# A change to a kernel

A Trainium2 kernel in Tile. Each change is traced through the code before it is run; then its result is given, and at the end why.

## The inputs

From the reference program:

~~~python
D_MODEL = 1024
BATCH = 1
SEQ = 512
DEPTH = 2
CTX_LEN = 256
GRID_W = 64
N_EVEN = (DEPTH + 1) // 2
N_ODD = DEPTH // 2
EPS = 1e-6
MLA_HEADS = 8
QK_NOPE = 64
QK_ROPE = 32
QK_HEAD = QK_NOPE + QK_ROPE
V_HEAD = 64
Q_LORA = 384
KV_LORA = 256
ROPE_BASE = 10000.0
Q_BLOCK = 128
FNET_GROUPS = 4
FNET_GROUP_W = 128
FNET_W = FNET_GROUPS * FNET_GROUP_W
CONF_GROUPS = 4
CONF_W = 512
CONF_WIDTH = 31
SC_W = 512
SC_WIDTH = 3
D_FF = -(-8 * D_MODEL // (3 * 256)) * 256
EVEN_KV_END = Q_LORA + KV_LORA + QK_ROPE
EVEN_IN = EVEN_KV_END + FNET_W
EVEN_MIX = MLA_HEADS * V_HEAD + FNET_W
ODD_IN = 2 * CONF_W + 3 * SC_W
ODD_MIX = CONF_W + SC_W
kernel_name = 'hybrid_mla_fnet_conformer_shortconv_dit'
_drawn_inputs = setup_inputs
def setup_inputs(seed: int = 0) -> dict:
    key = jax.random.key(seed)
    keys = iter(jax.random.split(key, 40))
    def normal(shape, scale):
        return jax.random.normal(next(keys), shape, jnp.float32) * scale
    def gain(shape):
        return 1.0 + 0.05 * jax.random.normal(next(keys), shape, jnp.float32)
    E, O, L, D = N_EVEN, N_ODD, DEPTH, D_MODEL
    return {
        'x': normal((BATCH, SEQ, D), 1.0),
        'c': normal((BATCH, D), 1.0),
        'ctx': normal((BATCH, CTX_LEN, D), 1.0),
        'c_ctx': normal((D,), 1.0),
        'ada_w': normal((L, D, 6 * D), 0.5 * D ** -0.5),
        'ada_b': normal((L, 6 * D), 0.02),
        'norm1_g': gain((L, D)),
        'norm2_g': gain((L, D)),
        'ffn_w1': normal((L, D, D_FF), D ** -0.5),
        'ffn_w3': normal((L, D, D_FF), D ** -0.5),
        'ffn_w2': normal((L, D_FF, D), D_FF ** -0.5),
        'a_w_in': normal((E, D, EVEN_IN), D ** -0.5),
        'a_q_ln_g': gain((E, Q_LORA)),
        'a_kv_ln_g': gain((E, KV_LORA)),
        'a_w_uq': normal((E, Q_LORA, MLA_HEADS, QK_HEAD), Q_LORA ** -0.5),
        'a_w_uk': normal((E, KV_LORA, MLA_HEADS, QK_NOPE), KV_LORA ** -0.5),
        'a_w_uv': normal((E, KV_LORA, MLA_HEADS, V_HEAD), KV_LORA ** -0.5),
        'a_q_norm_g': gain((E, QK_HEAD)),
        'a_k_norm_g': gain((E, QK_HEAD)),
        'a_w_out': normal((E, EVEN_MIX, D), EVEN_MIX ** -0.5),
        'b_w_in': normal((O, D, ODD_IN), D ** -0.5),
        'b_conf_dw': normal((O, CONF_WIDTH, CONF_W), CONF_WIDTH ** -0.5),
        'b_conf_dw_b': normal((O, CONF_W), 0.02),
        'b_conf_ln_g': gain((O, CONF_W)),
        'b_conf_ln_b': normal((O, CONF_W), 0.02),
        'b_sc_dw': normal((O, SC_WIDTH, SC_W), SC_WIDTH ** -0.5),
        'b_w_out': normal((O, ODD_MIX, D), ODD_MIX ** -0.5),
    }
def setup_inputs(seed=0):
    import zlib
    import numpy as np
    out = dict(_drawn_inputs(seed))
    spreads = {}
    factors = {'ctx': 7.054,
     'c_ctx': 2.785,
     'a_q_ln_g': 8.0,
     'a_kv_ln_g': 8.0,
     'a_w_uq': 3.09,
     'a_w_uk': 3.393,
     'a_q_norm_g': 8.0,
     'a_k_norm_g': 8.0,
     'b_conf_dw_b': 8.0,
     'b_conf_ln_g': 49.45,
     'b_conf_ln_b': 122.67,
     'norm2_g': 5.574}
    for name, (base, spread) in spreads.items():
        noise = np.random.default_rng([zlib.crc32(name.encode()), seed]).standard_normal(out[name].shape)
        drawn = base * np.exp(spread * noise) if base else spread * noise
        out[name] = jnp.asarray(drawn.astype(out[name].dtype))
    for name, factor in factors.items():
        out[name] = (out[name] * factor).astype(out[name].dtype)
    return out
~~~

## The kernel

This version passes the check below. Parts that the changes do not touch are left out, as marked.

~~~python
from contextlib import ExitStack
import numpy as np
import concourse.bass as bass
import concourse.tile as tile
from concourse import mybir
from concourse._compat import with_exitstack
F32 = mybir.dt.float32
F32R = mybir.dt.float32r
BF16 = mybir.dt.bfloat16
AF = mybir.ActivationFunctionType
ALU = mybir.AluOpType
AX = mybir.AxisListType
PSUM = bass.MemoryType.PSUM
P = 128
D = 1024
KT = 8
S = 512
HS = 256
CT = 256
NK = CT + S
NH = 8
DH = 96
FF = 22
EPS = 1e-6
SA1, PU, PEC, PEG, PES, RB, TB, AB = 12, 6, 0, 0, 0, 3, 4, 2
W2CHUNKS = ((0, 8), (8, 8), (16, 6))
_VEC = {}
_off = 0
for _n, _w in (
    ("ada_b", 96), ("norm1", 16), ("norm2", 16), ("qln", 3), ("kvln", 2), ("qg", 1), ("kg", 1),
    ("dw", 124), ("dwb", 4), ("lng", 4), ("lnb", 4), ("scdw", 12),
):
    _VEC[_n] = (_off, _w)
    _off += _w
NVEC = _off
@with_exitstack
def tile_dit(
    ctx: ExitStack, tc: tile.TileContext,
    xT, ctxT, cc, ccT, ada, adan, vecs, rows, rope, ident_in, dft128, dftc, dfts,
    w_in0, w_cq, w_uq, w_uk, w_uv, w_out0, w_in1, w_out1, w1, w3, w2, out,
):
    nc = tc.nc
    V, A, G, T = nc.vector, nc.scalar, nc.gpsimd, nc.tensor
    const = ctx.enter_context(tc.tile_pool(name="const", bufs=1))
    units = ctx.enter_context(tc.tile_pool(name="units", bufs=3))
    big = ctx.enter_context(tc.tile_pool(name="big", bufs=1))
    tmp = ctx.enter_context(tc.tile_pool(name="tmp", bufs=4))
    sm = ctx.enter_context(tc.tile_pool(name="sm", bufs=4))
    pp = ctx.enter_context(tc.tile_pool(name="pp", bufs=8, space=PSUM))
    uid = [0]
    def nm(base):
        uid[0] += 1
        return f"{base}_{uid[0]}"
    def ps(shape=(P, S)):
        return pp.tile([P, S], F32, tag="ps", name=nm("ps"))
    def t2k(n=S):
        return tmp.tile([P, n], F32, tag="t", bufs=TB, name=nm("t"))
    def slot(i, shape, dt=F32):
        return big.tile(shape, dt, tag=f"S{i}", name=nm(f"s{i}"))
    def f32(ap):
        return ap.bitcast(F32)
    def split(hi, lo, src, eng=None):
        A.copy(hi, src)
        (eng or V).tensor_sub(lo, src, f32(hi))
    def unit(src, n, lo_eng=None, parts=P):
        raw = units.tile([P, 1032], F32, tag="wraw", bufs=RB, name=nm("wraw"))
        hi = units.tile([P, 1032], F32R, tag="whi", name=nm("whi"))
        lo = units.tile([P, 1032], F32R, tag="wlo", name=nm("wlo"))
        nc.sync.dma_start(raw[:, :n], src)
        split(hi[:, :n], lo[:, :n], raw[:, :n], lo_eng)
        return hi, lo
    def mm3(o, wh, wl, ah, al, start, stop):
        T.matmul(o, wh, ah, start=start, stop=False)
        T.matmul(o, wh, al, start=False, stop=False)
        T.matmul(o, wl, ah, start=False, stop=stop)
    X = [const.tile([P, S], F32, name=f"x{k}") for k in range(KT)]
    for k in range(KT):
        nc.sync.dma_start(X[k], xT[k])
    scb = const.tile([P, D], F32, name="scb")
    nc.sync.dma_start(scb, cc[0:1, :].partition_broadcast(P))
    vec = const.tile([P, NVEC], F32, name="vec")
    nc.sync.dma_start(vec, vecs)
    ident = const.tile([P, P], F32, name="ident")
    nc.sync.dma_start(ident, ident_in)
    ones = const.tile([P, P], F32, name="ones")
    V.memset(ones, 1.0)
    nhalf = const.tile([P, 1], F32, name="nhalf")
    V.memset(nhalf, -0.5)
    A.activation(scb, scb, AF.Silu)
    sc2 = const.tile([P, KT, 2], F32, name="sc2")
    nc.sync.dma_start(sc2, ccT)
    A.activation(sc2, sc2, AF.Silu)
    def vc(name, i=0, n=1):
        o = _VEC[name][0]
        return vec[:, o + i:o + i + n]
    def rsqrt_small(dst, src, n):
        G.tensor_tensor(dst, src, nhalf.to_broadcast([P, n]), ALU.pow)
    def ada_tile(dst, src, scv, raw=None, pin=False):
        if raw is None:
            raw = units.tile([P, D], F32, tag="ada", bufs=AB, name=nm("ada"))
            nc.sync.dma_start(raw, src)
        i = V.tensor_tensor_reduce(raw, raw, scv, 1.0, 0.0, ALU.mult, ALU.add, accum_out=dst)
        if pin:
            tc.keep_in_program_order(i)
    mods = {}
    def ada_gp(l, key):
        if key in ("s1", "s2"):
            gp = const.tile([P, KT], F32, name=f"gp_{l}_{key}")
            mods[l, key, "gp"] = gp
            V.scalar_tensor_tensor(gp, mods[l, key][:, 1::2], 1.0, vc("norm1" if key == "s1" else "norm2", l * 8, 8),
                                   ALU.add, ALU.mult)
    def ada_pe(m, base, n, which, then):
        st = {}
        def job(j):
            raw = units.tile([P, D], F32, tag="ada", bufs=AB, name=nm("adan"))
            nc.sync.dma_start(raw, adan[base + j])
            if j % 4 == 0:
                st["p"] = ps()
            o = st["p"][:, 2 * (j % 4):2 * (j % 4) + 2]
            for k in range(KT):
                T.matmul(o, raw[:, k * P:(k + 1) * P], sc2[:, k, :], start=(k == 0), stop=(k == KT - 1))
            if j % 4 == 3:
                V.tensor_add(m[:, j - 3:j + 1], st["p"][:, which:8:2], vc("ada_b", base + j - 3, 4))
            if j == n - 1:
                then()
        return [(lambda j=j: job(j)) for j in range(n)]
    def ada_jobs(l, key, base, n, pin=True, pe=False):
        m = const.tile([P, n], F32, name=f"m_{l}_{key}")
        mods[l, key] = m
        if pe:
            return ada_pe(m, base, n, 0, lambda: ada_gp(l, key))
        jobs = []
        for j in range(n):
            def job(j=j):
                ada_tile(m[:, j:j + 1], ada[l * 48 + base + j], scb, pin=pin)
                if j == n - 1:
                    V.tensor_add(m, m, vc("ada_b", l * 48 + base, n))
                    ada_gp(l, key)
            jobs.append(job)
        return jobs
    bg = []
    def pump(n):
        for _ in range(min(n, len(bg))):
            bg.pop(0)()
    def rstd_1(stat_mms, n, count):
# ... lines 146 to 149 left out
        ms = sm.tile([P, 4], F32, tag="ms", name=nm("ms"))
        V.tensor_scalar(ms[:, :nt], st[:, 0:2 * nt:2], 1.0 / count, EPS, ALU.mult, ALU.add)
        r = sm.tile([P, 4], F32, tag="r", name=nm("r"))
        rsqrt_small(r[:, :nt], ms[:, :nt], nt)
        dg = t2k()
        V.tensor_tensor(
            dg[:, :n].rearrange("p (t c) -> p t c", c=P), ident.unsqueeze(1).to_broadcast([P, nt, P]),
            r[:, :nt].unsqueeze(2).to_broadcast([P, nt, P]), ALU.mult)
        return dg
    def rstd_2(dg, n):
        b = ps()
        T.matmul(b[:, :n], ones, dg[:, :n], start=True, stop=True)
        return b
    def acc_stats(acc):
        return lambda o, t: T.matmul(o, acc[:, t * P:(t + 1) * P], ones[:, 0:2], start=True, stop=True)
    def rb_copy(b, n):
        rb = tmp.tile([P, HS], F32, tag="rb", bufs=2, name=nm("rb"))
        A.copy(rb[:, :n], b[:, :n])
        return rb
    def norm_tile(xk, rb, gp, sh, hi, lo):
        n = xk.shape[-1]
        t = t2k()
        V.scalar_tensor_tensor(t[:, :n], xk, gp, rb, ALU.mult, ALU.mult)
        A.activation(hi, t[:, :n], AF.Identity, bias=sh)
        V.scalar_tensor_tensor(lo, t[:, :n], sh, f32(hi), ALU.add, ALU.subtract)
    def alloc_h():
        hh = [slot(0, [P, 4, S], F32R), slot(1, [P, 4, S], F32R)]
        hl = [slot(2, [P, 4, S], F32R), slot(3, [P, 4, S], F32R)]
        return (lambda k, a=0, b=S: hh[k // 4][:, k % 4, a:b]), (lambda k, a=0, b=S: hl[k // 4][:, k % 4, a:b])
    accs = {}
    HALF = ((0, HS), (HS, S))
    class Norm:
        def __init__(self, sq, gp, shcols):
            self.sq, self.gp, self.shcols, self.dg, self.h = sq, gp, shcols, {}, None
        def s1(self, i):
            a, b = HALF[i]
            self.dg[i] = rstd_1(acc_stats(accs[self.sq][:, a:b]), HS, D)
        def s2(self, i):
            if self.h is None:
                self.h = alloc_h()
            hh, hl = self.h
            a, b = HALF[i]
            rb = rb_copy(rstd_2(self.dg[i], HS), HS)
            for k in range(KT):
                norm_tile(X[k][:, a:b], rb, self.gp[:, k:k + 1], self.shcols(k), hh(k, a, b), hl(k, a, b))
    delayed = []
    def later(n, fn):
        delayed.append([n, fn])
    def tick():
        for d in list(delayed):
            d[0] -= 1
            if d[0] <= 0:
                delayed.remove(d)
                d[1]()
    def flush():
        while delayed:
            tick()
    def residual(m, psum, gcol, a, b, sq):
        V.scalar_tensor_tensor(X[m][:, a:b], psum, gcol, X[m][:, a:b], ALU.mult, ALU.add)
        if sq is None:
            return
        if m == 0:
            accs[sq] = tmp.tile([P, S], F32, tag="acc", bufs=1, name=nm("acc"))
            A.activation(accs[sq][:, a:b], X[m][:, a:b], AF.Square)
        else:
            s = t2k()
            A.activation(s[:, a:b], X[m][:, a:b], AF.Square)
            V.tensor_add(accs[sq][:, a:b], accs[sq][:, a:b], s[:, a:b])
    acc0 = tmp.tile([P, S], F32, tag="acc", bufs=1, name="acc0")
# ... lines 219 to 225 left out
    m0 = const.tile([P, 16], F32, name="m0")
    gp0 = const.tile([P, KT], F32, name="gp0")
    h_hi, h_lo = alloc_h()
    wkv = [slot(4 + i, [P, 3, 2, 288], F32R) for i in range(3)]
    wfn = [slot(7 + i, [P, 2, 2, S], F32R) for i in range(4)]
    def wkvt(k, hl, a, b):
        return wkv[k // 3][:, k % 3, hl, a:b]
    kv_ps, kr_ps, fn_ps = [], None, []
    for k in range(KT):
# ... lines 235 to 238 left out
        raw = units.tile([P, 1032], F32, tag="wraw", bufs=RB, name=nm("wraw"))
# ... lines 240 to 244 left out
        if k == 0:
            b = rstd_2(rstd_1(acc_stats(acc0), S, D), S)
            rb0 = tmp.tile([P, S], F32, tag="acc", bufs=1, name="rb0")
# ... lines 248 to 259 left out
    kr = const.tile([P, 6, 32], F32, name="kr")
    def kr_tok(p, t0, nt):
        kT = t2k()
        V.tensor_copy(kT[:32, :nt * P], p[:32, :nt * P])
        o = ps()
        for t in range(nt):
            T.transpose(o[:, t * 32:(t + 1) * 32], kT[:32, t * P:(t + 1) * P], ident[:32, :32])
        V.tensor_copy(kr[:, t0:t0 + nt, :].rearrange("p t c -> p (t c)"), o[:, :nt * 32])
    ckv_h = slot(9, [P, 2, NK], F32R)
    ckv_l = slot(10, [P, 2, NK], F32R)
    xf_h = slot(7, [P, 4, S], F32R)
    xf_l = slot(8, [P, 4, S], F32R)
    r_kv = sm.tile([P, 6], F32, tag="r_kv", bufs=1, name="r_kv")
    r_q = sm.tile([P, 4], F32, tag="r_q", bufs=1, name="r_q")
    def evac_lat(psums, n, hi, lo, c0, gname, r_dst, count):
        sqt = []
        for i, p in enumerate(psums):
            q = t2k()
            A.activation(q[:, :n], p[:, :n], AF.Square)
            sqt.append(q)
            g = vc(gname, i)
            A.activation(hi[:, i, c0:c0 + n], p[:, :n], AF.Identity, scale=g)
            V.scalar_tensor_tensor(lo[:, i, c0:c0 + n], p[:, :n], g, f32(hi[:, i, c0:c0 + n]), ALU.mult, ALU.subtract)
        def stats():
            nt = n // P
            st = ps()
            for t in range(nt):
                for i in range(len(psums)):
                    T.matmul(st[:, 2 * t:2 * t + 2], sqt[i][:, t * P:(t + 1) * P], ones[:, 0:2],
                             start=(i == 0), stop=(i == len(psums) - 1))
            ms = sm.tile([P, 4], F32, tag="ms", name=nm("ms"))
            V.tensor_scalar(ms[:, :nt], st[:, 0:2 * nt:2], 1.0 / count, EPS, ALU.mult, ALU.add)
            rsqrt_small(r_dst, ms[:, :nt], nt)
        return stats
# ... lines 294 to 296 left out
    rp = const.tile([P, 4, 32], F32, name="rp")
    nc.sync.dma_start(rp, rope)
    gq = const.tile([P, 192], F32, name="gq")
    nc.sync.dma_start(gq, rows.partition_broadcast(P))
    tabs = {}
    for nme, o in (("q", 0), ("k", 96)):
        g1t = const.tile([P, 4, 32], F32, name=f"tab1{nme}")
        g2t = const.tile([P, 4, 32], F32, name=f"tab2{nme}")
        def gb(a):
            return gq[:, o + a:o + a + 16].unsqueeze(1).to_broadcast([P, 4, 16])
# ... lines 307 to 310 left out
        tabs[nme] = (g1t, g2t)
    def weave(main, *fillers):
        n = len(main)
        done = [0] * len(fillers)
        for i, m in enumerate(main):
            m()
            for j, f in enumerate(fillers):
                upto = -(-(i + 1) * len(f) // n)
                while done[j] < upto:
                    f[done[j]]()
                    done[j] += 1
# ... lines 322 to 327 left out
    cm = const.tile([P, 16], F32, name="cm")
    cgp = const.tile([P, KT], F32, name="cgp")
    cst = {}
    def ctx_ada(k, s):
        def f():
            ada_tile(cm[:, 2 * k + s:2 * k + s + 1], ada[2 * k + s], sccb, pin=True)
            if (k, s) == (KT - 1, 1):
                V.tensor_add(cm, cm, vc("ada_b", 0, 16))
                V.scalar_tensor_tensor(cgp, cm[:, 1::2], 1.0, vc("norm1", 0, 8), ALU.add, ALU.mult)
        return f
    def ctx_sq(k):
        def f():
            if k == 0:
                cst["acc"] = tmp.tile([P, S], F32, tag="acc", bufs=1, name="cacc")
                A.activation(cst["acc"][:, :CT], cx[:, 0, :], AF.Square)
            else:
                q = t2k()
                A.activation(q[:, :CT], cx[:, k, :], AF.Square)
                V.tensor_add(cst["acc"][:, :CT], cst["acc"][:, :CT], q[:, :CT])
        return f
    def ctx_s1():
        cst["dg"] = rstd_1(acc_stats(cst["acc"][:, :CT]), CT, D)
    def ctx_s2():
        cst["rb"] = rb_copy(rstd_2(cst["dg"], CT), CT)
    hc_h = slot(11, [P, KT, CT], F32R)
    hc_l = slot(12, [P, KT, CT], F32R)
    def ctx_h(k):
        def f():
            norm_tile(cx[:, k, :], cst["rb"], cgp[:, k:k + 1], cm[:, 2 * k:2 * k + 1], hc_h[:, k, :], hc_l[:, k, :])
        return f
    cq_h = slot(14, [P, 3, S], F32R)
    cq_l = slot(13, [P, 3, S], F32R)
    cq_ps = []
    def cq_unit(i):
        def f():
            wh, wl = unit(w_cq[i], D)
            p = ps()
            for k in range(KT):
                c = slice(k * P, (k + 1) * P)
                mm3(p, wh[:, c], wl[:, c], h_hi(k), h_lo(k), k == 0, k == KT - 1)
            cq_ps.append(p)
        return f
    def cgp_make():
        V.scalar_tensor_tensor(cgp, cm[:, 1::2], 1.0, vc("norm1", 0, 8), ALU.add, ALU.mult)
    if PEC:
        ada_c = ada_pe(cm, 0, 16, 1, cgp_make)
    else:
        ada_c = [ctx_ada(k, s) for k in range(KT) for s in range(2)]
    csq = [ctx_sq(k) for k in range(KT)]
    g1s = ada_jobs(0, "g1", 16, 8, pe=PEG)
    weave([cq_unit(0), lambda: (kv_stats(), kr_tok(kr_ps, 2, 4)), cq_unit(1), cq_unit(2)], g1s)
    def out_half(w_src, half, hi, lo, gcol, sq, nxt=None):
        ust = {}
        def step(m, a, b):
            def f():
                if m // 2 not in ust:
                    ust[m // 2] = unit(w_src[half, m // 2], D)
                wh, wl = ust[m // 2]
                if ("p", m) not in ust:
                    ust["p", m] = ps()
                p = ust["p", m][:, a:b]
                for k in range(4):
                    c = slice(((m % 2) * 4 + k) * P, ((m % 2) * 4 + k + 1) * P)
                    mm3(p, wh[:, c], wl[:, c], hi(k, a, b), lo(k, a, b), k == 0, k == 3)
                residual(m, p, gcol[:, m:m + 1], a, b, sq)
            return f
        if nxt is None:
            return [step(m, 0, S) for m in range(8)]
        steps = [step(m, 0, S) for m in range(4)] + [step(m, 0, HS) for m in range(4, 8)]
        return steps + [step(4, HS, S), lambda: nxt.s1(0), step(5, HS, S), step(6, HS, S), lambda: nxt.s2(0),
                        step(7, HS, S)]
    yf_h = slot(2, [P, 4, S], F32R)
    yf_l = slot(3, [P, 4, S], F32R)
    fst = {}
    def f_load():
        fst["d"] = unit(dft128, 256)
        fst["c"] = unit(dftc, 4 * 258)
        fst["s"] = unit(dfts, 4 * 258)
    def f_a(g, tt):
        def f():
            if tt == 0:
                fst["fa", g] = slot(g % 2, [P, 2, 4, 256], F32R)
            fa = fst["fa", g]
            dh, dl = fst["d"]
            for t in (tt, tt + 1):
                p = ps()
                c = slice(t * P, (t + 1) * P)
                T.matmul(p[:, :256], xf_h[:, g, c], dh[:, :256], start=True, stop=False)
                T.matmul(p[:, :256], xf_h[:, g, c], dl[:, :256], start=False, stop=False)
                T.matmul(p[:, :256], xf_l[:, g, c], dh[:, :256], start=False, stop=True)
                split(fa[:, 0, t, :], fa[:, 1, t, :], p[:, :256])
        return f
    def f_b(g, s):
        def f():
            fa = fst["fa", g]
            bh, bl = fst["cs"[s]]
            p = ps()
            for t in range(4):
                c = slice(t * 258, (t + 1) * 258)
                a = slice(s * P, (s + 1) * P)
                mm3(p[:, :258], fa[:, 0, t, a], fa[:, 1, t, a], bh[:, c], bl[:, c], t == 0, t == 3)
            if s == 0:
                fst["p", g] = p
                return
            pc = fst["p", g]
            q = t2k()
            A.copy(q[:, :258], p[:, :258])
            y = t2k()
            V.tensor_sub(y[:, :257], pc[:, :257], q[:, :257])
            V.tensor_add(y[:, 257:512][:, ::-1], pc[:, 1:256], q[:, 1:256])
            split(yf_h[:, g, :], yf_l[:, g, :], y)
        return f
    fsteps = [f_load]
    for g in range(5):
        for s in range(2):
            if g < 4:
                fsteps.append(f_a(g, 2 * s))
            if g > 0:
                fsteps.append(f_b(g - 1, s))
    cq_stats = evac_lat(cq_ps, S, cq_h, cq_l, 0, "qln", r_q, 384)
    krs = const.tile([P, 6], F32, name="krs")
    krot = const.tile([P, 6, 32], F32, name="krot")
    def kr_prep(t0, nt):
        def f():
            ksq = t2k()
            n = nt * 32
            src = kr[:, t0:t0 + nt, :]
            V.tensor_mul(ksq[:, :n].rearrange("p (t c) -> p t c", c=32), src, src)
            V.reduce_sum(krs[:, t0:t0 + nt], ksq[:, :n].rearrange("p (t c) -> p t c", c=32), axis=AX.X)
            V.tensor_scalar(krs[:, t0:t0 + nt], krs[:, t0:t0 + nt], DH * EPS, None, ALU.add)
            if t0 == 0:
                V.tensor_mul(krot[:, 0:2, :], src, gq[:, 96 + 64:192].unsqueeze(1).to_broadcast([P, 2, 32]))
                return
            k1t, k2t = tabs["k"]
            V.tensor_mul(krot[:, 2:6, :], src, k1t)
            kr2 = t2k()
            kr2v = kr2[:, :128].rearrange("p (t c) -> p t c", c=32)
            V.tensor_mul(kr2v[:, :, 0:16], src[:, :, 16:32], k2t[:, :, 0:16])
            V.tensor_mul(kr2v[:, :, 16:32], src[:, :, 0:16], k2t[:, :, 16:32])
            V.tensor_sub(krot[:, 2:6, 0:16], krot[:, 2:6, 0:16], kr2v[:, :, 0:16])
            V.tensor_add(krot[:, 2:6, 16:32], krot[:, 2:6, 16:32], kr2v[:, :, 16:32])
        return f
    ktok = [None] * 3
    vh = [slot(i, [P, 2, NH, P], F32R) for i in (4, 5, 6)]
    vl = [None] * 2
    kst = {}
    def kv_load():
        kst["uk"] = unit(w_uk, D)
        kst["uv"] = unit(w_uv, D)
        for i in range(3):
            G.memset(f32(vh[i][:, :, :, 64:128]), 1.0)
    def kv_a(t):
        def f():
            tc_ = slice(t * P, (t + 1) * P)
            (ukh, ukl), (uvh, uvl) = kst["uk"], kst["uv"]
            kp = ps()
            for i in range(2):
                c = slice(i * S, (i + 1) * S)
                mm3(kp, ckv_h[:, i, tc_], ckv_l[:, i, tc_], ukh[:, c], ukl[:, c], i == 0, i == 1)
            rc = r_kv[:, t:t + 1]
            q = t2k()
            A.activation(q, kp, AF.Square, scale=rc)
            ss = sm.tile([P, NH], F32, tag="ss", name=nm("ss"))
            V.reduce_sum(ss, q.rearrange("p (h c) -> p h c", c=64), axis=AX.X)
            V.tensor_scalar(ss, ss, krs[:, t:t + 1], 1.0 / DH, ALU.add, ALU.mult)
            rh = sm.tile([P, NH], F32, tag="rh", name=nm("rh"))
            rsqrt_small(rh, ss, NH)
            vp = ps()
            for i in range(2):
                c = slice(i * S, (i + 1) * S)
                mm3(vp, ckv_h[:, i, tc_], ckv_l[:, i, tc_], uvh[:, c], uvl[:, c], i == 0, i == 1)
            vpv = vp.rearrange("p (h c) -> p h c", c=64)
            vhd = vh[t // 2][:, t % 2, :, 0:64]
            A.activation(vhd, vpv, AF.Identity, scale=rc)
            if vl[t // 3] is None:
                vl[t // 3] = slot((0, 1)[t // 3], [P, 3, NH, 64], F32R)
            V.scalar_tensor_tensor(vl[t // 3][:, t % 3], vpv, rc, f32(vhd), ALU.mult, ALU.subtract)
            kst[t] = (kp, rh)
        return f
    def kv_b(t):
        def f():
            kp, rh = kst[t]
            rs = sm.tile([P, NH], F32, tag="rs", name=nm("rs"))
            V.tensor_scalar(rs, rh, r_kv[:, t:t + 1], None, ALU.mult)
            if ktok[t // 2] is None:
                ktok[t // 2] = slot((2, 3, 11)[t // 2], [P, 2, NH, DH])
            kd = ktok[t // 2][:, t % 2]
            V.tensor_mul(kd[:, :, 0:64], kp.rearrange("p (h c) -> p h c", c=64),
                         rs.unsqueeze(2).to_broadcast([P, NH, 64]))
            V.tensor_mul(kd[:, :, 64:96], krot[:, t, :].unsqueeze(1).to_broadcast([P, NH, 32]),
                         rh.unsqueeze(2).to_broadcast([P, NH, 32]))
        return f
    qtok = [None] * 2
    def q_load():
        kst["uq"] = [unit(w_uq[i], 768) for i in range(3)]
    def q_a(t):
        def f():
            uq = kst["uq"]
            tc_ = slice(t * P, (t + 1) * P)
            ss = sm.tile([P, NH], F32, tag="ss", name=nm("ss"))
            qps = []
            for hf in range(2):
                p = ps()
                c = slice(hf * 384, (hf + 1) * 384)
                for i in range(3):
                    mm3(p[:, :384], cq_h[:, i, tc_], cq_l[:, i, tc_], uq[i][0][:, c], uq[i][1][:, c], i == 0, i == 2)
                qps.append(p)
                q = t2k()
                A.activation(q[:, :384], p[:, :384], AF.Square, scale=r_q[:, t:t + 1])
                V.reduce_sum(ss[:, hf * 4:hf * 4 + 4], q[:, :384].rearrange("p (h c) -> p h c", c=DH), axis=AX.X)
            V.tensor_scalar(ss, ss, 1.0 / DH, EPS, ALU.mult, ALU.add)
            rh = sm.tile([P, NH], F32, tag="rh", name=nm("rh"))
            rsqrt_small(rh, ss, NH)
            kst["q", t] = (qps, rh)
        return f
    def q_b(t):
        def f():
            qps, rh = kst["q", t]
            rs = sm.tile([P, NH], F32, tag="rs", name=nm("rs"))
            V.tensor_scalar(rs, rh, r_q[:, t:t + 1], None, ALU.mult)
            if qtok[t // 2] is None:
                qtok[t // 2] = slot((12, 9)[t // 2], [P, 2, NH, DH])
            qd = qtok[t // 2][:, t % 2]
            for hf in range(2):
                V.tensor_mul(qd[:, hf * 4:hf * 4 + 4, :], qps[hf][:, :384].rearrange("p (h c) -> p h c", c=DH),
                             rs[:, hf * 4:hf * 4 + 4].unsqueeze(2).to_broadcast([P, 4, DH]))
            q1t, q2t = tabs["q"]
            r2 = t2k()
            r2v = r2[:, :256].rearrange("p (h c) -> p h c", c=32)
            def tb(tab, a, b):
                return tab[:, t, a:b].unsqueeze(1).to_broadcast([P, NH, b - a])
            V.tensor_mul(r2v[:, :, 0:16], qd[:, :, 80:96], tb(q2t, 0, 16))
            V.tensor_mul(r2v[:, :, 16:32], qd[:, :, 64:80], tb(q2t, 16, 32))
            V.tensor_mul(qd[:, :, 64:96], qd[:, :, 64:96], tb(q1t, 0, 32))
            V.tensor_sub(qd[:, :, 64:80], qd[:, :, 64:80], r2v[:, :, 0:16])
            V.tensor_add(qd[:, :, 80:96], qd[:, :, 80:96], r2v[:, :, 16:32])
        return f
    def ctx_proj():
        kvc_ps = [ps(), ps()]
        krc_ps = ps()
        for i in range(2):
            for k in range(KT):
                mm3(kvc_ps[i][:, :CT], wkvt(k, 0, i * P, (i + 1) * P), wkvt(k, 1, i * P, (i + 1) * P),
                    hc_h[:, k, :], hc_l[:, k, :], k == 0, k == KT - 1)
        for k in range(KT):
            mm3(krc_ps[:32, :CT], wkvt(k, 0, 256, 288), wkvt(k, 1, 256, 288), hc_h[:, k, :], hc_l[:, k, :],
                k == 0, k == KT - 1)
        cst["stats"] = evac_lat(kvc_ps, CT, ckv_h, ckv_l, 0, "kvln", r_kv[:, 0:2], 256)
        cst["kr"] = krc_ps
    def ctx_tail():
        cst["stats"]()
        kr_tok(cst["kr"], 0, 2)
        kr_prep(0, 2)()
    kr_prep(2, 4)()
    hcs = [ctx_h(k) for k in range(KT)]
    g1 = mods[0, "g1"]
    fout = out_half(w_out0, 1, lambda k, a, b: yf_h[:, k, a:b], lambda k, a, b: yf_l[:, k, a:b], g1, None)
    weave(fsteps[:2] + [cq_stats] + fsteps[2:] + fout, csq[:4] + ada_c[:4] + csq[4:] + ada_c[4:8] + [ctx_s1] +
          ada_c[8:12] + [ctx_s2] + ada_c[12:] + hcs)
    kv_load()
    weave([kv_a(2), kv_a(3), kv_b(2), kv_a(4), kv_b(3), ctx_proj, kv_a(5), kv_b(4), ctx_tail, kv_b(5),
           kv_a(0), kv_a(1), kv_b(0), kv_b(1)])
    weave([q_load, q_a(0), q_a(1), q_b(0), q_a(2), q_b(1), q_a(3), q_b(2), q_b(3)])
    kTt = [slot(i, [P, 2, NK], F32R) for i in (10, 13)]
    qTt = slot(14, [P, 2, 2, S], F32R)
    o_t = [slot(7, [P, 2, 2, S], F32R), slot(8, [P, 2, 2, S], F32R)]
    nmx = const.tile([P, 4, 97], F32R, name="nmx")
    identr = const.tile([P, P], F32R, name="identr")
    A.copy(identr, ident)
    G.memset(f32(nmx), 0.0)
    for i in range(2):
        G.memset(f32(kTt[i][96:97, 0, :]), 1.0)
    ost = {}
    def tr_evac(dst, o, n, p, g):
        A.activation(dst[0:96, 0, o:o + n], p[:96, :n], AF.Identity, scale=g)
        V.scalar_tensor_tensor(dst[0:96, 1, o:o + n], p[:96, :n], g, f32(dst[0:96, 0, o:o + n]),
                               ALU.mult, ALU.subtract)
    def a_tr(h):
        def f():
            kT, qT = kTt[h % 2], qTt[:, h % 2]
            p = ps()
            for t in range(4):
                T.transpose(p[:96, t * P:(t + 1) * P], qtok[t // 2][:, t % 2, h, :], ident)
            tr_evac(qT, 0, S, p, vc("qg")[:96])
            for a, n in ((0, 4), (4, 2)):
                p = ps()
                for t in range(n):
                    T.transpose(p[:96, t * P:(t + 1) * P], ktok[(a + t) // 2][:, (a + t) % 2, h, :], ident)
                tr_evac(kT, a * P, n * P, p, vc("kg")[:96])
        return f
    def a_max(h, tp):
        def f():
            kT, qT = kTt[h % 2], qTt[:, h % 2]
            if tp == 0:
                ost["mx", h] = sm.tile([P, 8], F32, tag="mx", name=nm("mx"))
            mx = ost["mx", h]
            pb = ps()
            for s in range(2):
                t = tp * 2 + s
                p = ps()
                T.matmul(p, qT[:96, 0, t * P:(t + 1) * P], kT[:96, 0, 0:S], start=True, stop=True)
                T.matmul(pb[:, s * 256:(s + 1) * 256], qT[:96, 0, t * P:(t + 1) * P], kT[:96, 0, S:NK],
                         start=True, stop=True)
                V.reduce_max(mx[:, t:t + 1], p, axis=AX.X)
            V.reduce_max(mx[:, 4 + 2 * tp:6 + 2 * tp], pb.rearrange("p (s c) -> p s c", c=256), axis=AX.X)
            if tp == 1:
                V.tensor_max(mx[:, 0:4], mx[:, 0:4], mx[:, 4:8])
                V.tensor_scalar(nmx[:, :, 96], mx[:, 0:4], -1.0, None, ALU.mult)
        return f
    def a_row(h):
        def f():
            qT = qTt[:, h % 2]
            p = ps()
            for t in range(4):
                T.matmul(p[:97, t * P:(t + 1) * P], nmx[:, t, :], identr, start=True, stop=True)
            A.copy(qT[96:97, 0, :], p[96:97, :])
        return f
    def a_score(h, tp):
        def f():
            kT, qT = kTt[h % 2], qTt[:, h % 2]
            raw = units.tile([P, 1032], F32, tag="wraw", bufs=RB, name=nm("praw"))
            hi = units.tile([P, 1032], F32R, tag="whi", name=nm("phi"))
            lo = units.tile([P, 1032], F32R, tag="wlo", name=nm("plo"))
            for s in range(2):
                t = tp * 2 + s
                c = slice(t * P, (t + 1) * P)
                p = ps()
                T.matmul(p, kT[:97, 0, c], qT[:97, 0, :], start=True, stop=False)
                T.matmul(p, kT[:96, 0, c], qT[:96, 1, :], start=False, stop=False)
                T.matmul(p, kT[:96, 1, c], qT[:96, 0, :], start=False, stop=True)
                A.activation(raw[:, s * S:(s + 1) * S], p, AF.Exp, scale=float(DH) ** -0.5)
            A.copy(hi[:, :1024], raw[:, :1024])
            V.tensor_sub(lo[:, :1024], raw[:, :1024], f32(hi[:, :1024]))
            ost["p", h, tp] = (hi, lo)
        return f
    def a_av(h, tp):
        def f():
            if tp == 0:
                ost["o", h] = ps()
            p = ost["o", h]
            hi, lo = ost["p", h, tp]
            for s in range(2):
                t = tp * 2 + s
                c = slice(s * S, (s + 1) * S)
                wh = vh[t // 2][:, t % 2, h, :]
                T.matmul(p, wh, hi[:, c], start=(t == 0), stop=False)
                T.matmul(p[:64], vl[t // 3][:, t % 3, h, :], hi[:, c], start=False, stop=False)
                T.matmul(p, wh, lo[:, c], start=False, stop=(t == 5))
            if tp < 2:
                return
            if h % 2 == 0:
                ost["su"] = t2k()
                ost["or"] = t2k()
            su, orw = ost["su"], ost["or"]
            a = 64 * (h % 2)
            A.copy(su[a:a + 64, :], p[64:128, :])
            A.copy(orw[a:a + 64, :], p[0:64, :])
            if h % 2 == 0:
                return
            V.reciprocal(su, su)
            V.tensor_mul(orw, orw, su)
            d = o_t[h // 4]
            j = (h // 2) % 2
            split(d[:, j, 0, :], d[:, j, 1, :], orw)
        return f
    asteps = [a_tr(0), a_tr(1), a_max(0, 0), a_max(0, 1), a_row(0)]
    for h in range(NH + 1):
        if h < NH:
            asteps.append(a_score(h, 0))
        if h > 0:
            asteps.append(a_av(h - 1, 2))
        if h == NH:
            break
        nx = h + 1 < NH
        if nx:
            asteps.append(a_max(h + 1, 0))
        asteps += [a_score(h, 1), a_av(h, 0)]
        if nx:
            asteps.append(a_max(h + 1, 1))
        asteps += [a_score(h, 2), a_av(h, 1)]
        if nx:
            asteps.append(a_row(h + 1))
        if h + 2 < NH:
            asteps.append(a_tr(h + 2))
    s2s = ada_jobs(0, "s2", 24, 16, pe=PES)
    weave(asteps, s2s[:SA1])
    n2_0 = Norm("n2_0", None, None)
    oout = out_half(w_out0, 0, lambda k, a, b: o_t[k // 2][:, k % 2, 0, a:b],
                    lambda k, a, b: o_t[k // 2][:, k % 2, 1, a:b], g1, "n2_0", n2_0)
    weave(oout[:4], s2s[SA1:])
    n2_0.gp, n2_0.shcols = mods[0, "s2", "gp"], lambda k: mods[0, "s2"][:, 2 * k:2 * k + 1]
    for f in oout[4:]:
        f()
    def proj(srcs, nrm, done, first=3, lo_eng=None):
        hh, hl = nrm.h
        n = len(srcs)
        head = [unit(s, D, lo_eng) for s in srcs[:first]]
        pss = [ps() for _ in range(first)]
        def mm(u, k, a, b):
            c = slice(k * P, (k + 1) * P)
            wh, wl = head[u]
            mm3(pss[u][:, a:b], wh[:, c], wl[:, c], hh(k, a, b), hl(k, a, b), k == 0, k == KT - 1)
        for k in range(KT):
            for u in range(first):
# ... lines 732 to 740 left out
        for i in range(first, n):
            wh, wl = unit(srcs[i], D, lo_eng)
            p = ps()
            for k in range(KT):
                c = slice(k * P, (k + 1) * P)
                mm3(p, wh[:, c], wl[:, c], hh(k), hl(k), k == 0, k == KT - 1)
            done(i, p)
    def ffn(l, nrm, sq_next=None, make_next=None):
        gt = {}
        held = {}
        def done(i, p):
            f = i // 2
            if i % 2 == 0:
                s = t2k()
                A.activation(s, p, AF.Silu)
                held[f] = s
                return
            g = t2k()
            V.tensor_mul(g, p, held.pop(f))
            if f % 2 == 0:
# ... lines 761 to 767 left out
        proj(srcs, nrm, done)
        g2 = mods[l, "g2"]
        for mt in range(KT):
            chunks = [unit(w2[l, mt, :, a:a + n, :], n * P) for a, n in W2CHUNKS]
            p = ps()
            nxt = None
            if mt == KT - 1 and make_next is not None:
                pump(len(bg))
                nxt = make_next()
            for hf, (a, b) in enumerate(((0, S),) if mt < KT - 1 else HALF):
                for ci, ((wh, wl), (k0, n)) in enumerate(zip(chunks, W2CHUNKS)):
                    for kk in range(n):
                        f = k0 + kk
                        c = slice(kk * P, (kk + 1) * P)
                        d = gt[f // 2]
                        mm3(p[:, a:b], wh[:, c], wl[:, c], d[:, f % 2, 0, a:b], d[:, f % 2, 1, a:b], f == 0, f == FF - 1)
                    if nxt is not None and hf == 1 and ci < 2:
                        (nxt.s1, nxt.s2)[ci](0)
                residual(mt, p[:, a:b], g2[:, mt:mt + 1], a, b, sq_next)
                if sq_next is None:
                    nc.sync.dma_start(out[mt, :, a:b], X[mt][:, a:b])
            pump(2)
        return nxt
    bg.extend(ada_jobs(0, "g2", 40, 8))
    bg.extend(ada_jobs(1, "s1", 0, 16))
    bg.extend(ada_jobs(1, "g1", 16, 8))
    bg.extend(ada_jobs(1, "s2", 24, 16))
    bg.extend(ada_jobs(1, "g2", 40, 8))
    n1_1 = ffn(0, n2_0, "n1_1",
               lambda: Norm("n1_1", mods[1, "s1", "gp"], lambda k: mods[1, "s1"][:, 2 * k:2 * k + 1]))
    sc_h = slot(13, [P, 4, S], F32R)
    sc_l = slot(14, [P, 4, S], F32R)
# ... lines 800 to 802 left out
    def cpump(n):
        for i in range(n):
            if not cq_:
                return
            q = cq_[i % min(2, len(cq_))]
            q.pop(0)()
            if not q:
                cq_.remove(q)
    def conv_jobs(j, cp):
        acc = ps()
# ... lines 813 to 815 left out
        for w in range(31):
            def job(w=w):
                wc = vec[:, o + w:o + w + 1]
                if w == 0:
                    A.activation(acc, cp[:, 0:S], AF.Identity, scale=wc, bias=vc("dwb", j))
                else:
                    V.scalar_tensor_tensor(acc if w < 30 else st1["acc", j], cp[:, w:w + S], wc, acc, ALU.mult, ALU.add)
            jobs.append(job)
        jobs.append(lambda: later(2, lambda: ln(j)))
        return jobs
    def ln(j):
        acc = st1["acc", j]
        p = ps()
        T.matmul(p, ones, acc, start=True, stop=True)
        V.scalar_tensor_tensor(acc, p, -1.0 / P, acc, ALU.mult, ALU.add)
        q = t2k()
        A.activation(q, acc, AF.Square)
        def s1():
            dg = rstd_1(acc_stats(q), S, P)
            later(1, lambda: s2(dg))
        def s2(dg):
            V.tensor_mul(acc, acc, rstd_2(dg, S))
            y = t2k()
            A.activation(y, acc, AF.Silu, scale=vc("lng", j), bias=vc("lnb", j))
            cf[j] = slot(4 + j, [P, 2, S], F32R)
            split(cf[j][:, 0, :], cf[j][:, 1, :], y)
# ... lines 842 to 901 left out
    def tok(m):
        return (m / np.sqrt(S)).astype(np.float32).reshape(4, P, 258).transpose(1, 0, 2).reshape(P, 4 * 258)
    return rope, d128, tok(np.cos(a)), tok(np.sin(a)), np.eye(P, dtype=np.float32)
def _unit_cols(w, m):
    k, n = w.shape
    return w.reshape(k // P, P, n // m, m).transpose(2, 1, 0, 3).reshape(n // m, P, (k // P) * m)
def kernel(**inputs):
# ... lines 909 to 911 left out
    def cols(a):
        return a.reshape(-1, P).T
# ... lines 914 to 918 left out
    ada = v["ada_w"].reshape(2, D, 48, P).transpose(0, 2, 3, 1)[:, ordr].reshape(96, P, D)
# ... lines 920 to 923 left out
    def gcol(a):
        return np.concatenate([a[:64], one, one])[:, None]
# ... lines 926 to 929 left out
    rope, d128, dftc, dfts, ident = _consts()
    wi = v["a_w_in"][0]
    def out_units(w):
        return w.reshape(2, 4, P, 4, 2, P).transpose(0, 3, 2, 4, 1, 5).reshape(2, 4, P, D)
# ... lines 934 to 957 left out
    for name, a in arrays.items():
        a = np.ascontiguousarray(a)
        feed[f"in_{name}"] = a
        args.append(nc.dram_tensor(f"in_{name}", a.shape, mybir.dt.from_np(a.dtype), kind="ExternalInput").ap())
    args.append(nc.dram_tensor("out_0", (8, P, S), F32, kind="ExternalOutput").ap())
# ... lines 963 to 968 left out
~~~

## The check

Each version is built for the chip and then run in the instruction-level simulator with its race detector on. The run must end, and the outputs must be finite and agree with the reference within bounds. A version can fail by a data race, a semaphore race, a deadlock, NaN or inf, wrong values, a read of memory that it has not written, or a refusal by the build. The simulator fills memory that was never written with NaN and refuses most reads of bytes that still belong to an earlier tile. Tile gives a tile its slot at its first write; tiles of one tag take their slots in the order in which the code first writes them, while other ready work may be reordered; a deadlock over slots is found when the kernel is built. The race detector takes semaphore waits and drains, with what follows from them, as order. Queue order serves between TensorE's matmuls and transposes, except in the row-tile case below; on another engine it does not order a compute instruction's write after an earlier compute instruction's read, whatever the distance. It also counts as data races, when nothing orders them, two engines on one PSUM bank and 32-partition quadrant, reads included; two matmuls from different row tiles of one tiling mode into one bank and quadrant; and two Pool instructions in which different Q7 cores both read or both write the same 16 partitions, the cores being counted from each operand's start partition. A wait on an engine's compute instruction covers its earlier compute instructions. Most reads of SBUF or PSUM bytes last written under another tensor's name are refused, padding included.

## Change 1, to the kernel above

~~~diff
--- before.py
+++ after.py
@@ -22,7 +22,7 @@
 DH = 96
 FF = 22
 EPS = 1e-6
-SA1, PU, PEC, PEG, PES, RB, TB, AB = 12, 6, 0, 0, 0, 3, 4, 2
+SA0, SA1, PU, PEC, PEG, PES, RB, TB, AB = 0, 12, 6, 0, 0, 0, 3, 4, 2
 W2CHUNKS = ((0, 8), (8, 8), (16, 6))
 _VEC = {}
 _off = 0
@@ -468,18 +468,19 @@
             V.tensor_add(krot[:, 2:6, 16:32], krot[:, 2:6, 16:32], kr2v[:, :, 16:32])
         return f
     ktok = [None] * 3
-    vh = [slot(i, [P, 2, NH, P], F32R) for i in (4, 5, 6)]
+    vh = []
     vl = [None] * 2
     kst = {}
     def kv_load():
         kst["uk"] = unit(w_uk, D)
         kst["uv"] = unit(w_uv, D)
         for i in range(3):
+            vh.append(slot((4, 5, 6)[i], [P, 2, NH, P], F32R))
             G.memset(f32(vh[i][:, :, :, 64:128]), 1.0)
     def kv_a(t):
         def f():
             tc_ = slice(t * P, (t + 1) * P)
-            (ukh, ukl), (uvh, uvl) = kst["uk"], kst["uv"]
+            ukh, ukl = kst["uk"]
             kp = ps()
             for i in range(2):
                 c = slice(i * S, (i + 1) * S)
@@ -492,6 +493,13 @@
             V.tensor_scalar(ss, ss, krs[:, t:t + 1], 1.0 / DH, ALU.add, ALU.mult)
             rh = sm.tile([P, NH], F32, tag="rh", name=nm("rh"))
             rsqrt_small(rh, ss, NH)
+            kst[t] = (kp, rh)
+        return f
+    def kv_v(t):
+        def f():
+            tc_ = slice(t * P, (t + 1) * P)
+            uvh, uvl = kst["uv"]
+            rc = r_kv[:, t:t + 1]
             vp = ps()
             for i in range(2):
                 c = slice(i * S, (i + 1) * S)
@@ -502,7 +510,6 @@
             if vl[t // 3] is None:
                 vl[t // 3] = slot((0, 1)[t // 3], [P, 3, NH, 64], F32R)
             V.scalar_tensor_tensor(vl[t // 3][:, t % 3], vpv, rc, f32(vhd), ALU.mult, ALU.subtract)
-            kst[t] = (kp, rh)
         return f
     def kv_b(t):
         def f():
@@ -546,7 +553,74 @@
             rs = sm.tile([P, NH], F32, tag="rs", name=nm("rs"))
             V.tensor_scalar(rs, rh, r_q[:, t:t + 1], None, ALU.mult)
             if qtok[t // 2] is None:
-                qtok[t // 2] = slot((12, 9)[t // 2], [P, 2, NH, DH])
+                qtok[t // 2] = slot((7, 8)[t // 2], [P, 2, NH, DH])
+            qd = qtok[t // 2][:, t % 2]
+            for hf in range(2):
+                V.tensor_mul(qd[:, hf * 4:hf * 4 + 4, :], qps[hf][:, :384].rearrange("p (h c) -> p h c", c=DH),
+                             rs[:, hf * 4:hf * 4 + 4].unsqueeze(2).to_broadcast([P, 4, DH]))
+            q1t, q2t = tabs["q"]
+            r2 = t2k()
+            r2v = r2[:, :256].rearrange("p (h c) -> p h c", c=32)
+            def tb(tab, a, b):
+                return tab[:, t, a:b].unsqueeze(1).to_broadcast([P, NH, b - a])
+            V.tensor_mul(r2v[:, :, 0:16], qd[:, :, 80:96], tb(q2t, 0, 16))
+            V.tensor_mul(r2v[:, :, 16:32], qd[:, :, 64:80], tb(q2t, 16, 32))
+            V.tensor_mul(qd[:, :, 64:96], qd[:, :, 64:96], tb(q1t, 0, 32))
+            V.tensor_sub(qd[:, :, 64:80], qd[:, :, 64:80], r2v[:, :, 0:16])
+            V.tensor_add(qd[:, :, 80:96], qd[:, :, 80:96], r2v[:, :, 16:32])
+        return f
+    def ctx_proj():
+        kvc_ps = [ps(), ps()]
+        krc_ps = ps()
+        for i in range(2):
+            for k in range(KT):
+                mm3(kvc_ps[i][:, :CT], wkvt(k, 0, i * P, (i + 1) * P), wkvt(k, 1, i * P, (i + 1) * P),
+                    hc_h[:, k, :], hc_l[:, k, :], k == 0, k == KT - 1)
+        for k in range(KT):
+            mm3(krc_ps[:32, :CT], wkvt(k, 0, 256, 288), wkvt(k, 1, 256, 288), hc_h[:, k, :], hc_l[:, k, :],
+                k == 0, k == KT - 1)
+        cst["stats"] = evac_lat(kvc_ps, CT, ckv_h, ckv_l, 0, "kvln", r_kv[:, 0:2], 256)
+        cst["kr"] = krc_ps
+    def ctx_tail():
+        cst["stats"]()
+        kr_tok(cst["kr"], 0, 2)
+        kr_prep(0, 2)()
+    kr_prep(2, 4)()
+    hcs = [ctx_h(k) for k in range(KT)]
+    g1 = mods[0, "g1"]
+    fout = out_half(w_out0, 1, lambda k, a, b: yf_h[:, k, a:b], lambda k, a, b: yf_l[:, k, a:b], g1, None)
+    weave(fsteps[:2] + [cq_stats] + fsteps[2:] + fout, csq[:4] + ada_c[:4] + csq[4:] + ada_c[4:8] + [ctx_s1] +
+          ada_c[8:12] + [ctx_s2] + ada_c[12:] + hcs)
+    qtok = [None] * 2
+    def q_load():
+        kst["uq"] = [unit(w_uq[i], 768) for i in range(3)]
+    def q_a(t):
+        def f():
+            uq = kst["uq"]
+            tc_ = slice(t * P, (t + 1) * P)
+            ss = sm.tile([P, NH], F32, tag="ss", name=nm("ss"))
+            qps = []
+            for hf in range(2):
+                p = ps()
+                c = slice(hf * 384, (hf + 1) * 384)
+                for i in range(3):
+                    mm3(p[:, :384], cq_h[:, i, tc_], cq_l[:, i, tc_], uq[i][0][:, c], uq[i][1][:, c], i == 0, i == 2)
+                qps.append(p)
+                q = t2k()
+                A.activation(q[:, :384], p[:, :384], AF.Square, scale=r_q[:, t:t + 1])
+                V.reduce_sum(ss[:, hf * 4:hf * 4 + 4], q[:, :384].rearrange("p (h c) -> p h c", c=DH), axis=AX.X)
+            V.tensor_scalar(ss, ss, 1.0 / DH, EPS, ALU.mult, ALU.add)
+            rh = sm.tile([P, NH], F32, tag="rh", name=nm("rh"))
+            rsqrt_small(rh, ss, NH)
+            kst["q", t] = (qps, rh)
+        return f
+    def q_b(t):
+        def f():
+            qps, rh = kst["q", t]
+            rs = sm.tile([P, NH], F32, tag="rs", name=nm("rs"))
+            V.tensor_scalar(rs, rh, r_q[:, t:t + 1], None, ALU.mult)
+            if qtok[t // 2] is None:
+                qtok[t // 2] = slot((7, 8)[t // 2], [P, 2, NH, DH])
             qd = qtok[t // 2][:, t % 2]
             for hf in range(2):
                 V.tensor_mul(qd[:, hf * 4:hf * 4 + 4, :], qps[hf][:, :384].rearrange("p (h c) -> p h c", c=DH),
@@ -587,37 +661,43 @@
     kv_load()
     weave([kv_a(2), kv_a(3), kv_b(2), kv_a(4), kv_b(3), ctx_proj, kv_a(5), kv_b(4), ctx_tail, kv_b(5),
            kv_a(0), kv_a(1), kv_b(0), kv_b(1)])
-    weave([q_load, q_a(0), q_a(1), q_b(0), q_a(2), q_b(1), q_a(3), q_b(2), q_b(3)])
-    kTt = [slot(i, [P, 2, NK], F32R) for i in (10, 13)]
-    qTt = slot(14, [P, 2, 2, S], F32R)
-    o_t = [slot(7, [P, 2, 2, S], F32R), slot(8, [P, 2, 2, S], F32R)]
+    kTt, o_t = [], []
     nmx = const.tile([P, 4, 97], F32R, name="nmx")
     identr = const.tile([P, P], F32R, name="identr")
     A.copy(identr, ident)
     G.memset(f32(nmx), 0.0)
-    for i in range(2):
-        G.memset(f32(kTt[i][96:97, 0, :]), 1.0)
+    def a_alloc():
+        for i in (12, 13):
+            kTt.append(slot(i, [P, 2, NK], F32R))
+            G.memset(f32(kTt[-1][96:97, 0, :]), 1.0)
+        ost["qT"] = slot(14, [P, 2, 2, S], F32R)
+        for i in (9, 10):
+            o_t.append(slot(i, [P, 2, 2, S], F32R))
     ost = {}
     def tr_evac(dst, o, n, p, g):
         A.activation(dst[0:96, 0, o:o + n], p[:96, :n], AF.Identity, scale=g)
         V.scalar_tensor_tensor(dst[0:96, 1, o:o + n], p[:96, :n], g, f32(dst[0:96, 0, o:o + n]),
                                ALU.mult, ALU.subtract)
-    def a_tr(h):
-        def f():
-            kT, qT = kTt[h % 2], qTt[:, h % 2]
+    def a_trq(h):
+        def f():
+            qT = ost["qT"][:, h % 2]
             p = ps()
             for t in range(4):
                 T.transpose(p[:96, t * P:(t + 1) * P], qtok[t // 2][:, t % 2, h, :], ident)
             tr_evac(qT, 0, S, p, vc("qg")[:96])
-            for a, n in ((0, 4), (4, 2)):
-                p = ps()
-                for t in range(n):
-                    T.transpose(p[:96, t * P:(t + 1) * P], ktok[(a + t) // 2][:, (a + t) % 2, h, :], ident)
-                tr_evac(kT, a * P, n * P, p, vc("kg")[:96])
-        return f
+        return f
+    def a_trk(h, a, n):
+        def f():
+            p = ps()
+            for t in range(n):
+                T.transpose(p[:96, t * P:(t + 1) * P], ktok[(a + t) // 2][:, (a + t) % 2, h, :], ident)
+            tr_evac(kTt[h % 2], a * P, n * P, p, vc("kg")[:96])
+        return f
+    def a_tr(h):
+        return lambda: (a_trq(h)(), a_trk(h, 2, 4)(), a_trk(h, 0, 2)())
     def a_max(h, tp):
         def f():
-            kT, qT = kTt[h % 2], qTt[:, h % 2]
+            kT, qT = kTt[h % 2], ost["qT"][:, h % 2]
             if tp == 0:
                 ost["mx", h] = sm.tile([P, 8], F32, tag="mx", name=nm("mx"))
             mx = ost["mx", h]
@@ -636,7 +716,7 @@
         return f
     def a_row(h):
         def f():
-            qT = qTt[:, h % 2]
+            qT = ost["qT"][:, h % 2]
             p = ps()
             for t in range(4):
                 T.matmul(p[:97, t * P:(t + 1) * P], nmx[:, t, :], identr, start=True, stop=True)
@@ -644,7 +724,7 @@
         return f
     def a_score(h, tp):
         def f():
-            kT, qT = kTt[h % 2], qTt[:, h % 2]
+            kT, qT = kTt[h % 2], ost["qT"][:, h % 2]
             raw = units.tile([P, 1032], F32, tag="wraw", bufs=RB, name=nm("praw"))
             hi = units.tile([P, 1032], F32R, tag="whi", name=nm("phi"))
             lo = units.tile([P, 1032], F32R, tag="wlo", name=nm("plo"))
@@ -690,7 +770,11 @@
             j = (h // 2) % 2
             split(d[:, j, 0, :], d[:, j, 1, :], orw)
         return f
-    asteps = [a_tr(0), a_tr(1), a_max(0, 0), a_max(0, 1), a_row(0)]
+    pre = [q_load, q_a(0), q_a(1), q_b(0), ctx_proj, q_a(2), q_b(1), q_a(3), q_b(2), ctx_tail, kv_load, kv_a(2), q_b(3),
+           kv_a(3), kv_a(4), kv_b(2), kv_a(5), kv_b(3), kv_a(0), kv_b(4), kv_a(1), kv_b(5), kv_v(2), kv_b(0), kv_v(3),
+           kv_b(1), a_alloc, a_trq(0), a_trk(0, 2, 4), kv_v(4), a_trk(0, 0, 2), kv_v(5), a_max(0, 0), a_max(0, 1),
+           kv_v(0), a_tr(1), kv_v(1), a_row(0)]
+    asteps = []
     for h in range(NH + 1):
         if h < NH:
             asteps.append(a_score(h, 0))
@@ -710,7 +794,8 @@
         if h + 2 < NH:
             asteps.append(a_tr(h + 2))
     s2s = ada_jobs(0, "s2", 24, 16, pe=PES)
-    weave(asteps, s2s[:SA1])
+    weave(pre, s2s[:SA0])
+    weave(asteps, s2s[SA0:SA1])
     n2_0 = Norm("n2_0", None, None)
     oout = out_half(w_out0, 0, lambda k, a, b: o_t[k // 2][:, k % 2, 0, a:b],
                     lambda k, a, b: o_t[k // 2][:, k % 2, 1, a:b], g1, "n2_0", n2_0)
~~~

### Trace

1. Hunks in order.
 - Constants: `SA0 = 0` is added.
 - kv hunks: `vh` becomes a list filled in `kv_load` on tags S4, S5, S6. `kv_a` loses its V part, which becomes `kv_v`.
 - Hunk -546,+553: the qtok slots become (7, 8). About 67 lines are added after that line: the rest of a `q_b`, then `ctx_proj`, `ctx_tail`, a call `kr_prep(2, 4)()`, `hcs`, `g1`, `fout`, a `weave(fsteps...)` call, `qtok`, `q_load`, `q_a` and the start of a second `q_b`.
 - Hunk -587: `weave([q_load, ...])` goes. `kTt`, `qT` and `o_t` are made in `a_alloc` on tags S12, S13, S14, S9, S10. `a_tr` is split into `a_trq` and `a_trk`.
 - Last hunks: a `pre` list that holds q_load, q_a, kv_load, kv_a, ctx_proj, ctx_tail and the rest, with `weave(pre, s2s[:SA0])` before `weave(asteps, s2s[SA0:SA1])`.

2. What executes, in order? The added lines of hunk -546 contain calls, not only definitions: `kr_prep(2, 4)()` and `weave(fsteps[:2] + [cq_stats] + fsteps[2:] + fout, ...)`. No line of the diff removes the old copies, which stand after the second `q_b` and run again. The context of hunk -587 also keeps `kv_load()` and `weave([kv_a(2), ... kv_b(1)])`, while `pre` names the same steps once more. So the FNet weave runs twice, the kv steps run twice, and `ctx_proj` runs twice (once in the kept weave, once in `pre`). No removed line cancels any of these.

3. Does Python stop while tracing? `weave(pre, [])` has one empty filler: `upto = -(-(i+1)*0//n) = 0`, so its inner loop is not entered. The first FNet weave uses `hcs`, `fout`, `csq` and `ada_c`, all defined by then. `fst["fa", g]` is replaced by a new tile on the second pass. `vh` grows to six entries, and the second `kv_load` writes `vh[0..2]` again; entries 3 to 5 are never written or read. No printed name is used before it is bound, so tracing reaches the scheduler.

4. Do the new slots alone conflict? qtok on S7 and S8 follows `xf_h` and `xf_l`, whose last readers are the `f_a` steps of the second weave, ahead of any `q_b`. `o_t` on S9 and S10 follows `ckv_h` and `ckv_l`, read last in `kv_v(1)`, before the first `split(d[...])`. `kTt` on S12 and S13 follows `hc_l` and `cq_l`, which were read last in `ctx_proj` and `q_a(3)`, both earlier in `pre`. These placements are consistent. Operand kinds do not change: the memsets stay in SBUF on Pool, and PSUM is read by A and V only.

5. What does the second FNet weave do to tiles held from before? `cq_stats = evac_lat(cq_ps, ...)` runs its body once. For three psums it does `q = t2k()`, `A.activation(q[:, :n], ...)` and `sqt.append(q)`. These three tiles have tag "t", which has `bufs=TB`, that is 4. Their later reader is the closure: `T.matmul(st[:, 2*t:2*t+2], sqt[i][...], ...)`. In the passing code it was called once, as main step 2 of the weave, after which all three slots returned.

 After the change `cq_stats` is called in the first weave and again in the second. It reads the same three `sqt` tiles both times. A tile's release depends on all its accessors, so the three slots stay taken until the matmuls of the second call. From `evac_lat` to that point, tag "t" has 4 - 3 = 1 slot to give.

6. Does anything in between need two "t" tiles at once? `kr_prep(2, 4)`: `ksq` is last read by `reduce_sum`, then `kr2` is written, so one slot is enough. `ctx_sq(k)`: one `q`, read at once by `tensor_add`. `rstd_1` as used by ctx_s1: `dg`, one tile, though it is held until `rstd_2`.

 `f_b(0, 1)` in the first weave:
 `q = t2k()`; `A.copy(q[:, :258], p[:, :258])`; `y = t2k()`; `V.tensor_sub(y[:, :257], pc[:, :257], q[:, :257])`; `V.tensor_add(y[:, 257:512][:, ::-1], pc[:, 1:256], q[:, 1:256])`.
 The first write of `y` reads `q`, and a second read of `q` follows into `y`. So `q` and `y` must be live together: two slots, with one available.

7. Could the second `cq_stats` be hoisted early enough to free the `sqt` slots? Its matmuls write `st = ps()`, tag "ps". Tiles of one tag are first written in code order. Ahead of that `st` in tag "ps" stand the `p` tiles of the first weave's `fout`: `ust["p", m] = ps()`, first written by `mm3(p, ..., hi(k, a, b), ...)`, where `hi` is `yf_h[:, k, a:b]`. With k from 0 to 3 these read every group of yf, and group 0 comes from `split(yf_h[:, 0, :], yf_l[:, 0, :], y)`, which needs the `y` of step 6. So the second `st` cannot be written before that `y`.

8. The cycle is closed: `y` needs a "t" slot. One slot is held by `q`, whose release needs `tensor_add` into `y`. Three are held by `sqt`, whose release needs the second `cq_stats`. That needs its `st`, which follows the `fout` psum tiles, which need `yf_h` and so `y`. No reordering of ready work breaks it, because each edge is a data dependency, a release or the first-write order of a tag. Before this point the single slot suffices: csq tiles return after their `tensor_add`, and a ctx `dg` in the same tag could only take that slot, never add one.

9. Remaining places. `kv_load` writes `vh` on S4 to S6 while two later `ctx_proj` calls still read `wkv` there. The memset waits for both reads and ctx_proj does not need vh, so that alone can be met by reordering. In the kept weave `kv_b(4)` writes `ktok[2]` on S11, held by `hc_h` until the `ctx_proj` in `pre`; this adds pressure on the 8 "ps" banks but need not be settled.

10. Were scheduling to succeed, `fout` would run twice: `residual` does `X = psum*g1 + X`, so the FNet half of the mix would be added to X twice. The outputs would be finite and wrong. This ranks after step 8, since the slot cycle is met while building.

11. Lines left out (`rstd_1` partly, the definition of `cx`) do not touch steps 5 to 8. The forecast is a slot deadlock on tag "t", found at build on every schedule, with doubled FNet values behind it.

Verdict before the run: it deadlocks (chance of passing: 2 in 100).

### Result

The version deadlocked.

~~~text
DeadlockException: Deadlock detected!
Tile s4_314_1742 (needed by I-1743, InstMemset from kernel.py::479) is waiting for a slot of tag 'S4' of pool 'big' (bufs=1); all of that tag's slots are held by s4_12_132.
Tile s5_315_1744 (needed by I-1745, InstMemset from kernel.py::479) is waiting for a slot of tag 'S5' of pool 'big' (bufs=1); all of that tag's slots are held by s5_13_133.
Tile s6_316_1746 (needed by I-1747, InstMemset from kernel.py::479) is waiting for a slot of tag 'S6' of pool 'big' (bufs=1); all of that tag's slots are held by s6_14_134.
Tile cacc_1228 (needed by I-1229, InstActivation from kernel.py::342) is waiting for a slot of tag 'acc' of pool 'tmp' (bufs=1); all of that tag's slots are held by cacc_698.
Tile s14_65_513 (needed by I-658, InstActivation from kernel.py::281) is waiting for a slot of tag 'S14' of pool 'big' (bufs=1); all of that tag's slots are held by s14_61_504.
Tile whi_173_1025 (needed by I-1028, InstTensorCopy from kernel.py::63) is waiting for a slot of tag 'whi' of pool 'units' (bufs=3); all of that tag's slots are held by whi_102_687, whi_105_693, whi_99_681.
Tile wraw_195_1158 (needed by I-1161, InstDMACopy from kernel.py::69) is waiting for a slot of tag 'wraw' of pool 'units' (bufs=3); all of that tag's slots are held by wraw_172_1024, wraw_180_1070, wraw_187_1112.
Tile t_131_821 (needed by I-822, InstTensorTensor from kernel.py::436) is waiting for a slot of tag 't' of pool 'tmp' (bufs=4); all of that tag's slots are held by t_130_819, t_93_656, t_94_660, t_95_664.
Tile ada_142_876 (needed by I-877, InstDMACopy from kernel.py::101) is waiting for a slot of tag 'ada' of pool 'units' (bufs=2); all of that tag's slots are held by ada_138_858, ada_139_861.
If the tiles on a line above must be live at the same time, raise bufs= for their tag or give some of them another tag.
  line 1048, in kernel: with tile.TileContext(nc) as tc:
~~~

## Trying a fix

Steps 5 to 8 found it: tag 't' (bufs=4) is held by t_130, the `q` of `f_b`, and by the three `sqt` tiles t_93, t_94, t_95, while t_131 is `y`. The second FNet weave must go, and the kept kv calls that `pre` repeats.

~~~diff
--- before.py
+++ after.py
@@ -653,13 +653,4 @@
         kr_tok(cst["kr"], 0, 2)
         kr_prep(0, 2)()
-    kr_prep(2, 4)()
-    hcs = [ctx_h(k) for k in range(KT)]
-    g1 = mods[0, "g1"]
-    fout = out_half(w_out0, 1, lambda k, a, b: yf_h[:, k, a:b], lambda k, a, b: yf_l[:, k, a:b], g1, None)
-    weave(fsteps[:2] + [cq_stats] + fsteps[2:] + fout, csq[:4] + ada_c[:4] + csq[4:] + ada_c[4:8] + [ctx_s1] +
-          ada_c[8:12] + [ctx_s2] + ada_c[12:] + hcs)
-    kv_load()
-    weave([kv_a(2), kv_a(3), kv_b(2), kv_a(4), kv_b(3), ctx_proj, kv_a(5), kv_b(4), ctx_tail, kv_b(5),
-           kv_a(0), kv_a(1), kv_b(0), kv_b(1)])
     kTt, o_t = [], []
     nmx = const.tile([P, 4, 97], F32R, name="nmx")
~~~

Each step now runs once: `sqt` is released by the single `cq_stats`, and `vh` is first written after the only `ctx_proj`. The repeated definitions left behind only rebind names. The order of `pre` is now exercised for the first time. Counted from the code it holds at most 5 "ps" banks, 3 "t" tiles and 3 "rh" tiles, and S7 to S14 change hands after their last readers. The left-out slots of `cx` and `gt` remain the main risk. Chance of passing: 87 in 100.

The patched version passed the check.

The run confirms that the patched version builds and meets the check; it was not run on a chip. The patch cures the fault and keeps `pre` and the new slots; redundant definitions of `q_a`, `q_b` and others stay. One edit took out both the second FNet weave and the repeated kv steps, so neither deletion is proven alone. The forecast's counts of live tiles were not tested separately, and what it says of `cx` and `gt` rests on left-out lines.

## Why change 1 failed

The deciding rules are that a tile is released only after all its accessors, and that tiles of one tag are first written in code order. Both are given for Tile. Before the change one `cq_stats` call let the three `sqt` slots return ahead of `f_b`. The waits of the message on tags other than "t" are likely consequences; S14 is held by `sccb`, whose allocation is not printed.

On a chip. The build stops while the instructions are being ordered, so no program exists and nothing reaches a chip.

The trace in hindsight. Steps 5 to 8 decided it and hold. The doubt in step 9 about `ktok[2]` on S11 is not settled, since the message does not name S11; S4 to S6, which step 9 thought could be met by reordering, do appear as waiting, likely behind the cycle on "t". The doubled `fout` of step 10 was not run; the patched version runs one `fout` in one weave, so it lacks that fault. Step 11 set aside `cx`, and the cycle on "t" does not need it.

To carry over. When an edit repeats a block that calls closures made once, list the tiles each closure still reads at its second call, and count them against the `bufs` of their tag over everything written between the two calls.
